# A change to a kernel

A Trainium2 kernel in raw Bass. Each change is traced through the code before it is run; then its result is given, and at the end why.

## The inputs

From the reference program:

~~~python
D_MODEL = 1024
BATCH = 1
SEQ = 512
DEPTH = 1
MIX_WIDTH = D_MODEL
N_BRANCH = 3
CONV_A_K = 3
CONF_K = 31
CHUNK = 128
SGU_HEADS = 8
SGU_HEAD_DIM = MIX_WIDTH // SGU_HEADS
D_FF = 4 * D_MODEL
EPS = 1e-6
IN_COLS = 3 * MIX_WIDTH + 2 * MIX_WIDTH + 2 * MIX_WIDTH + N_BRANCH * D_MODEL
SPLITS = tuple(int(s) for s in np.cumsum([MIX_WIDTH] * 7 + [D_MODEL] * 2))
kernel_name = "hybrid_conv_sgu_gated_block"
_drawn_inputs = setup_inputs
def setup_inputs(seed: int = 0) -> dict:
    key = jax.random.key(seed)
    ks = jax.random.split(key, 24)
    n = jax.random.normal
    f32 = jnp.float32
    def gain(k, shape):
        return 1.0 + 0.05 * n(k, shape, f32)
    return {
        "x": n(ks[0], (BATCH, SEQ, D_MODEL), f32),
        "norm_mix_pre": gain(ks[1], (DEPTH, D_MODEL)),
        "norm_mix_post": gain(ks[2], (DEPTH, D_MODEL)),
        "norm_ffn_pre": gain(ks[3], (DEPTH, D_MODEL)),
        "norm_ffn_post": gain(ks[4], (DEPTH, D_MODEL)),
        "w_in": n(ks[5], (DEPTH, D_MODEL, IN_COLS), f32) * D_MODEL ** -0.5,
        "conv_a_w": n(ks[6], (DEPTH, CONV_A_K, MIX_WIDTH), f32) * CONV_A_K ** -0.5,
        "conf_dw_w": n(ks[7], (DEPTH, CONF_K, MIX_WIDTH), f32) * CONF_K ** -0.5,
        "conf_dw_b": 0.02 * n(ks[8], (DEPTH, MIX_WIDTH), f32),
        "conf_ln_g": gain(ks[9], (DEPTH, MIX_WIDTH)),
        "conf_ln_b": 0.02 * n(ks[10], (DEPTH, MIX_WIDTH), f32),
        "sgu_ln_g": gain(ks[11], (DEPTH, MIX_WIDTH)),
        "sgu_ln_b": 0.02 * n(ks[12], (DEPTH, MIX_WIDTH), f32),
        "sgu_ws": n(ks[13], (DEPTH, SGU_HEADS, CHUNK, CHUNK), f32) * CHUNK ** -0.5,
        "sgu_b": 1.0 + 0.1 * n(ks[14], (DEPTH, SGU_HEADS, CHUNK), f32),
        "w_branch": n(ks[15], (DEPTH, N_BRANCH, MIX_WIDTH, D_MODEL), f32) * MIX_WIDTH ** -0.5,
        "w_out": n(ks[16], (DEPTH, D_MODEL, D_MODEL), f32) * D_MODEL ** -0.5,
        "w_ff1": n(ks[17], (DEPTH, D_MODEL, D_FF), f32) * D_MODEL ** -0.5,
        "w_ff2": n(ks[18], (DEPTH, D_FF, D_MODEL), f32) * D_FF ** -0.5,
    }
def setup_inputs(seed=0):
    import zlib
    import numpy as np
    out = dict(_drawn_inputs(seed))
    spreads = {}
    factors = {'conf_dw_b': 4.471,
     'conf_ln_g': 2.931,
     'conf_ln_b': 8.0,
     'sgu_ln_g': 4.687,
     'sgu_ln_b': 8.0}
    for name, (base, spread) in spreads.items():
        noise = np.random.default_rng([zlib.crc32(name.encode()), seed]).standard_normal(out[name].shape)
        drawn = base * np.exp(spread * noise) if base else spread * noise
        out[name] = __import__('jax').numpy.asarray(drawn.astype(out[name].dtype))
    for name, factor in factors.items():
        out[name] = (out[name] * factor).astype(out[name].dtype)
    return out
~~~

## The kernel

This version passes the check below. Parts that the changes do not touch are left out, as marked.

~~~python
from contextlib import ExitStack
import concourse.bass as bass
from concourse import mybir
F32 = mybir.dt.float32
F32R = mybir.dt.float32r
ALU = mybir.AluOpType
ACT = mybir.ActivationFunctionType
P = 128
D = 1024
SEQ = 512
KT = D // P
CH = SEQ // P
HALF = D // 2
CONV_A = 3
CONF_K = 31
PAD = CONF_K - 1
QUARTERS = 4
EPS = 1e-6
ROOT_D = 32
# ... lines 20 to 29 stand in the diff
COL_LN_G = COL_CONF_B + 1
COL_LN_B = COL_LN_G + 1
COL_SGU_G = COL_LN_B + 1
COL_SGU_B = COL_SGU_G + 1
COLS = COL_SGU_B + 1
ROW_MIX_PRE, ROW_MIX_POST, ROW_FFN_PRE, ROW_FFN_POST = range(4)
U_V = 0
U_MIX = U_V + 2 * CH
# ... lines 38 to 48 left out
SET_OF = {1: "11", 2: "12", 4: "22", 5: "22-21", 3: "21+12-11-22", 6: "21-22-11", 7: "11-21"}
# ... lines 50 to 70 left out
    _, f, product, h = piece_of(u)
# ... lines 72 to 74 left out
def ff_loads(u):
    many = sum(is_loaded(v) for v in earlier_in_slot(u))
# ... lines 77 to 83 left out
def source(u, added=False):
    q, f, product, h = piece_of(u)
# ... lines 86 to 88 left out
    at = 2 * (2 * k_half + n_half) if f == UP else CH * n_half + 2 * k_half
# ... lines 90 to 100 left out
    earlier = sum(2 * is_read(p, n) for p in range(q) for n in ORDER[DOWN])
# ... lines 102 to 108 left out
SQUARES = ((2, 0), (3, 0), (2, 1), (3, 1), (0, 1), (1, 1), (0, 0), (1, 0))
# ... lines 110 to 114 left out
BLOCKS = ((0, 0), (1, 0), (2, 0), (0, 1), (1, 1), (2, 1), (3, 0), (3, 1))
# ... lines 116 to 118 left out
class Count:
    def __init__(self, first, i=None, per=0):
        self.first, self.i, self.per = first, i, per
    def plus(self, n):
        return Count(self.first + n, self.i, self.per)
    def times(self, n, more=0):
        here = n * self.first + more
        return here if self.i is None else self.i * (n * self.per) + here
    @property
    def ring(self):
        return self.first % RING
    @property
    def raw(self):
        return self.first % RAW
# ... lines 133 to 139 stand in the diff
        def sb(name, shape, dt=F32):
            place[name] = -(-nc.sbuf_base // 32) * 32
            return ctx.enter_context(nc.sbuf_tensor(name, shape, dt))
        def over(name, shape, first, skip=0, dt=F32):
            return nc.alloc_sbuf_tensor_at(name, shape, dt, offset=place[first] + 4 * skip)
        def sem(name):
            return ctx.enter_context(nc.semaphore(name))
        raw = sb("raw", [P, RAW, D])
        w_hi = sb("w_hi", [P, RING, D], F32R)
        w_lo = sb("w_lo", [P, RING, D], F32R)
        b_hi = sb("b_hi", [P, KT, SEQ], F32R)
        b_lo = sb("b_lo", [P, KT, SEQ], F32R)
        a_hi = sb("a_hi", [P, KT, SEQ], F32R)
        a_lo = sb("a_lo", [P, KT, SEQ], F32R)
        c_hi = sb("c_hi", [P, KT, SEQ], F32R)
        c_lo = sb("c_lo", [P, KT, SEQ], F32R)
        wide = sb("wide", [P, CH * D])
        by_token = wide[:, :].rearrange("p (c n) -> p c n", c=CH)
# ... lines 158 to 160 left out
        row = [glu_flat[:, n * D:(n + 1) * D] for n in range(3)]
        weighted = glu_flat[:, 3 * D:4 * D]
        nrm = glu_flat[:, 0:KT * SEQ].rearrange("p (k t) -> p k t", k=KT)
        conf_flat = sb("conf", [P, KT * SEQ])
        conf = conf_flat[:, :].rearrange("p (k t) -> p k t", k=KT)
        resid = conf_flat[:, :].rearrange("p (c n) -> p c n", c=CH)
# ... lines 167 to 174 left out
        u_act = sb("u_act", [P, SEQ])
        y_s = sb("y_s", [P, SEQ])
        cols = sb("cols", [P, KT, COLS])
        ident = sb("ident", [P, P])
        mean_of = sb("mean_of", [P, P])
        ones = sb("ones", [P, P], F32R)
        bias = sb("bias", [P, P])
        bn = sb("bn", [P, CH, 2, 6])
        mv = sb("mv", [P, CH, 2])
        v_rstd = sb("v_rstd", [P, 2, CH])
        sumsq = sb("sumsq", [P, 6 * CH])
        meansq = sb("meansq", [P, 4 * CH])
# ... lines 187 to 192 stand in the diff
                 row[0], row[1], raw_d[:, 0, :], raw_d[:, 1, :]]
        def set_over(name, first, skip=0, many=4):
            return over(name, [P, many, CH, HALF_T], first, skip * D, dt=F32R)
        x_plain_hi, x_plain_lo = set_over("x_plain_hi", "b_hi"), set_over("x_plain_lo", "b_lo")
        x_diff_hi, x_diff_lo = set_over("x_diff_hi", "a_hi", 0, 3), set_over("x_diff_lo", "a_lo", 0, 3)
        h_hi, h_lo = set_over("h_hi", "c_hi"), set_over("h_lo", "c_lo")
        h22_hi, h22_lo = set_over("h22_hi", "a_hi", 3, 1), set_over("h22_lo", "a_lo", 3, 1)
# ... lines 200 to 207 left out
        def plain(name, first, skip=0):
            return over(name, [P, CH, HALF_T], first, skip * D)
        x_of = {"11": plain("x11", "b_hi", 3), "12": plain("x12", "b_lo", 3), "21": plain("x21", "y_a"),
                "22-21": plain("x22_21", "conf"), "21-22-11": plain("x_s2", "c_hi", 0),
                "21+12-11-22": plain("x_s4", "c_hi", 1), "11-21": plain("x_s3", "c_hi", 2)}
        h_of = {"22": plain("h22", "duo"), "21": plain("h21", "y_a"), "11": plain("h11", "conf", 0),
                "12": plain("h12", "conf", 1)}
        back = over("back", [P, CH, D], "b_hi")
        end = over("end", [P, 4, D], "b_lo")
        end_row = end[:, 0, :]
        last_weighted = {2: end[:, 1, :], 3: end[:, 2, :], 0: end[:, 3, :], 1: over("end_a", [P, D], "a_hi")}
        raw_loaded = [sem(f"raw_loaded{n}") for n in range(SLOTS)]
        summed = sem("summed")
# ... lines 221 to 227 stand in the diff
        w_hi_ready = sem("w_hi_ready")
        w_lo_ready = sem("w_lo_ready")
        unit_done = sem("unit_done")
        consts_ready = sem("consts_ready")
# ... lines 232 to 234 left out
        rstd_ready = sem("rstd_ready")
        normed = sem("normed")
        turned = sem("turned")
        act_hi_ready = sem("act_hi_ready")
        act_lo_ready = sem("act_lo_ready")
        v_ready = sem("v_ready")
# ... lines 241 to 302 left out
        def block_whole(engine, c, half, before, first_unit):
            if c < CH - 1:
                engine.wait_ge(block_done, before + BLOCKS.index((c, half)) + 1)
            else:
                engine.wait_ge(unit_done, first_unit + CH * (half + 1))
        block = ctx.enter_context(nc.Block())
        @block.sync
        def _(sp):
            def load(unit, slot):
                sp.dma_start(raw[:, slot, :], units_d[unit]).then_inc(raw_loaded[slot], 16)
# ... lines 313 to 327 stand in the diff
                    sp.wait_ge(w_lo_ready, i * RAW + (slot - RAW + 1))
                    load(i * RAW + slot, slot)
            def ff_load(q, f, product):
                for h in range(2):
                    u = ff_unit(q, f, product, h)
                    slot = ff_slot(u)
                    if earlier_in_slot(u) and slot < RAW:
                        sp.wait_ge(summed, sums_beside(q, f, h) - 2)
                    elif earlier_in_slot(u):
                        sp.wait_ge(w_lo_ready, earlier_in_slot(u)[-1] + 1)
                    elif slot < 2:
                        sp.wait_ge(w_lo_ready, u - RAW + 1)
                    elif slot < 4:
                        sp.wait_ge(spatial_done, KT)
                        sp.wait_ge(a_step, 3 * KT)
                        sp.wait_ge(s_step, 3 * KT)
                    elif slot < 6:
                        sp.wait_ge(y_c_lo, KT)
                    elif slot < 8:
                        sp.wait_ge(mixed_in, 4 * CH)
                    else:
                        sp.wait_ge(mixed_kept[CH - 2 + h], 16)
                        sp.wait_ge(sumsq_ready, 4 * CH)
                    sp.dma_start(slots[slot], units_d[source(u)]).then_inc(raw_loaded[slot], 16)
            def side_load(q, f):
                for h in range(2):
                    sp.wait_ge(w_lo_ready, ff_unit(q, f, 1, h) + 1)
# ... lines 355 to 359 left out
            for c in range(CH):
                if c == CH - 1:
                    ff_load(0, UP, 3)
                sp.wait_ge(mixed_in, 4 * c + 4)
                sp.dma_start(kept_d[c * P:(c + 1) * P, :], resid[:, c, :]).then_inc(mixed_kept[c], 16)
            side_load(0, UP)
            def behind_sums(q, f, product):
                u = ff_unit(q, f, product, 1)
                sp.wait_ge(raw_added[ff_slot(u)], sums_in_slot(u))
# ... lines 369 to 387 left out
            sp.wait_ge(unit_done, ff_unit(QUARTERS - 1, UP, 4, 1) + 1)
            for c in range(CH):
                sp.wait_ge(mixed_kept[c], 16)
            sp.dma_start(end_row, rows_d[ROW_FFN_POST:ROW_FFN_POST + 1, :].to_broadcast([P, D])
                         ).then_inc(end_row_loaded, 16)
            sp.dma_start(back[:, :, :], kept_d.rearrange("(c p) n -> p c n", p=P)).then_inc(back_loaded, 16)
            for n, c in enumerate(FINAL):
                for half in range(2):
                    sp.wait_ge(out_ready, 2 * n + half + 1)
                    w = slice(half * HALF, (half + 1) * HALF)
                    sp.dma_start(out_d[c * P:(c + 1) * P, w], by_token[:, c, w]).then_inc(out_stored, 16)
            sp.wait_ge(out_stored, 16 * 2 * CH)
        @block.gpsimd
        def _(pool):
            nc.gpsimd.memset(power[:, :], -0.5).then_inc(consts_ready, 1)
            nc.gpsimd.memset(ident[:, :], 0.0).then_inc(consts_ready, 1)
            nc.gpsimd.memset(mean_of[:, :], 1.0 / D).then_inc(consts_ready, 1)
            nc.gpsimd.memset(ones[:, :].bitcast(F32), 1.0).then_inc(consts_ready, 1)
            pool.wait_ge(consts_ready, 4)
            nc.gpsimd.affine_select(out=ident[:, :], in_=ident[:, :], compare_op=ALU.not_equal,
                                    fill=1.0, base=0, pattern=[[-1, P]],
                                    channel_multiplier=1).then_inc(consts_ready, 1)
            steps = 0
            def inverse_rms(n, column, second=None):
# ... lines 412 to 414 left out
                nc.gpsimd.tensor_scalar(meansq[:, n:n + 1], sumsq[:, column:column + 1], other, EPS,
                                        ALU.add, ALU.add).then_inc(meansq_step, 1)
# ... lines 417 to 434 left out
            nc.gpsimd.tensor_scalar(v_rstd[:, 0, :], mv[:, :, 1], 1.0, EPS, ALU.mult,
                                    ALU.add).then_inc(v_rstd_ready, 1)
# ... lines 437 to 444 left out
            for j in range(KT):
                pool.wait_ge(conf_tap, KT * (N_OWN + N_NEXT) + N_LATE * (j + 1))
                if j == 0:
                    pool.wait_ge(s_step, 3 * KT)
                    nc.gpsimd.tensor_copy(u_act[:, :], conf[:, j, :]).then_inc(chan_sum, 1)
                else:
                    pool.wait_ge(chan_sum, j)
                    nc.gpsimd.tensor_tensor(u_act[:, :], u_act[:, :], conf[:, j, :],
                                            ALU.add).then_inc(chan_sum, 1)
            for j in range(1, KT):
# ... lines 455 to 457 left out
                nc.gpsimd.tensor_tensor(nrm[:, 0, :], nrm[:, 0, :], nrm[:, j, :],
                                        ALU.add).then_inc(sq_sum, 1)
            def add_block(q, f, product, halves=(0, 1)):
                for h in halves:
                    u = ff_unit(q, f, product, h)
                    slot = ff_slot(u)
                    if is_loaded(u):
                        pool.wait_ge(raw_loaded[slot], ff_loads(u))
                    else:
                        pool.wait_ge(w_lo_ready, earlier_in_slot(u)[-1] + 1)
                    pool.dma_start(slots[slot], units_d[source(u, added=True)],
                                   accum_op=ALU.add).then_inc(raw_added[slot], 16)
# ... lines 470 to 490 left out
            for n, c in enumerate(FINAL):
                first = min(SQUARES.index((c, half)) for half in range(2))
                pool.wait_ge(sumsq_ready, 4 * CH + first + 1)
                nc.gpsimd.tensor_scalar(meansq[:, 3 * CH + n:3 * CH + n + 1],
                                        sumsq[:, 4 * CH + first:4 * CH + first + 1], EPS, 0.0,
                                        ALU.add, ALU.add).then_inc(meansq_step, 1)
        @block.scalar
        def _(act):
            def copy_hi(dst, src, scale=1.0):
                return nc.scalar.activation(dst, src, ACT.Copy, scale=scale)
            def split_hi(u, into=None, free=True):
                act.wait_ge(raw_loaded[u.raw], u.loads())
                if free and u.first >= RING:
                    act.wait_ge(unit_done, u.times(1, 1 - RING))
                copy_hi(w_hi[:, u.ring, :] if into is None else into,
                        raw[:, u.raw, :]).then_inc(w_hi_ready, 1)
            def ff_hi(u, into=None, free=True):
                slot = ff_slot(u)
                q, f, product, h = piece_of(u)
                if by_dma(u):
                    act.wait_ge(raw_added[slot], sums_in_slot(u))
                elif product == 7:
                    act.wait_ge(summed, sums_beside(q, f, h))
                else:
                    act.wait_ge(raw_loaded[slot], ff_loads(u))
                if free:
                    act.wait_ge(unit_done, u + 1 - RING)
                copy_hi(w_hi[:, u % RING, :] if into is None else into, slots[slot]).then_inc(w_hi_ready, 1)
            def after(u):
                act.wait_ge(unit_done, u.times(1, 1))
# ... lines 521 to 555 stand in the diff
                if j.first:
                    act.wait_ge(glu_ready, j.times(1))
                nc.scalar.activation(th, ps[:, 0, :], ACT.Tanh, scale=0.5).then_inc(th_ready, 1)
                split_hi(u.plus(RING))
                after(u.plus(1))
                split_hi(u.plus(1 + RING))
                act.wait_ge(cols_scaled, 1)
                act.wait_ge(glu_ready, j.times(1, 1))
                nc.scalar.activation(conf[:, tile, :], glu[:, tile, 0:SEQ], ACT.Identity,
                                     bias=cols[:, tile, COL_CONF_B:COL_CONF_B + 1],
                                     scale=cols[:, tile, COL_CONF:COL_CONF + 1]
# ... lines 567 to 570 left out
                nc.scalar.activation(v_tile[:, :, :], by_token[:, :, bass.ds(j.times(P), P)],
                                     ACT.Copy).then_inc(v_tile_ready, 1)
# ... lines 573 to 575 left out
                nc.scalar.activation(h_copy, ps[:, 2, :], ACT.Copy).then_inc(h_copied, 1)
# ... lines 577 to 582 left out
                nc.scalar.activation(y_a[:, :], prod[:, 0:SEQ], ACT.Copy,
                                     scale=cols[:, tile, COL_A:COL_A + 1]).then_inc(a_tap0, 1)
# ... lines 585 to 587 left out
                copy_hi(b_hi[:, tile, :], y_a[:, :]).then_inc(y_a_hi, 1)
# ... lines 589 to 591 left out
                nc.scalar.activation(u_act[:, :], ps[:, 5, :],
                                     ACT.Gelu_apprx_tanh).then_inc(u_ready, 1)
                split_hi(u.plus(5 + RING))
                act.wait_ge(s_step, j.times(3, 3))
                copy_hi(c_hi[:, tile, :], y_s[:, :]).then_inc(y_s_hi, 1)
# ... lines 597 to 601 left out
            def gate(u, n, b):
# ... lines 603 to 605 left out
                nc.scalar.activation(duo[:, b, :], ps[:, 2 * b, :], ACT.Tanh,
                                     scale=0.5).then_inc(gate_ready, 1)
# ... lines 608 to 619 left out
            for j in range(KT):
                u = Count(U_GATE + 2 * KT + 2 * j)
                gate(u, Count(KT + j), j % 2)
                if j in (2, 3):
                    for t in range(4 * (j - 2), 4 * (j - 1)):
                        act.wait_ge(centred, t + 1)
                        nc.scalar.activation(nrm[:, t, :], conf[:, t, :], ACT.Square).then_inc(squared, 1)
                if j == 5:
                    act.wait_ge(var_step, 2)
                    nc.scalar.activation(y_s[:, :], y_s[:, :], ACT.Sqrt).then_inc(conf_rstd, 1)
                behind_branch(u)
                for t in SILU_TILES.get(j, ()):
                    act.wait_ge(scaled, t + 1)
                    nc.scalar.activation(nrm[:, t, :], conf[:, t, :], ACT.Identity,
                                         bias=cols[:, t, COL_LN_B:COL_LN_B + 1],
                                         scale=cols[:, t, COL_LN_G:COL_LN_G + 1]).then_inc(affine, 1)
                    act.wait_ge(affine, t + 1)
                    nc.scalar.activation(conf[:, t, :], nrm[:, t, :], ACT.Tanh,
                                         scale=0.5).then_inc(silu_th, 1)
                for t in SILU_TILES.get(j, ()):
                    act.wait_ge(silu, t + 1)
                    copy_hi(b_hi[:, t, :], nrm[:, t, :], 0.5).then_inc(y_c_hi, 1)
            act.wait_ge(y_c_lo, KT)
            act.dma_start(resid[:, :, :], x_d.rearrange("(c p) n -> p c n", p=P)).then_inc(x_again, 16)
            for n, r in enumerate((ROW_MIX_POST, ROW_FFN_PRE)):
                act.dma_start(row[n], rows_d[r:r + 1, :].to_broadcast([P, D])).then_inc(rows_again, 16)
            with act.Fori(0, KT // 2) as i:
                for b in range(2):
# ... lines 648 to 652 left out
                    copy_hi(c_hi[:, j.times(1), :], merged[:, j.times(1), :], 0.5).then_inc(merged_hi, 1)
                    split_hi(u.plus(1 + RING))
            for n in range(CH):
                split_hi(Count(U_OUT + CH + n), resident(a_hi, n), free=False)
            def first_ff(units):
                for n in units:
                    act.wait_ge(unit_done, U_OUT + n + 1)
                    ff_hi(U_FF + n, free=False)
            def part(c):
# ... lines 662 to 668 stand in the diff
                        dst = x_of[name][:, :, part(c)]
                        nc.scalar.activation(dst, src, ACT.Copy).then_inc(x_copied, 1)
                        act.wait_ge(x_copied, 2 * c + g + 1)
                        copy_hi(xs_hi[name][:, :, part(c)], dst).then_inc(x_hi_ready, 1)
                    elif g == 0:
                        nc.scalar.activation(x_of["21"][:, :, part(c)], src, ACT.Copy).then_inc(x_copied, 1)
                    else:
                        copy_hi(xs_hi["22"][:, :, part(c)], src).then_inc(x_hi_ready, 1)
                if c >= 2:
# ... lines 678 to 682 left out
                    copy_hi(xs_hi["22-21"][:, :, part(c)], x_of["22-21"][:, :, part(c)]).then_inc(x_hi_ready, 1)
            def x_difference_hi(name, done):
                act.wait_ge(x_diff, done)
                copy_hi(xs_hi[name], x_of[name][:, :, :]).then_inc(x_hi_ready, 1)
# ... lines 687 to 708 left out
            def keep(q, product, name, h=None):
                bank = up_bank(q, product)
                if h is None:
                    dst, src = h_of[name][:, :, :], ps[:, bank:bank + 2, :]
                    src = src.rearrange("p b (e t) -> p (b e) t", e=2)
                else:
                    dst = h_of[name][:, 2 * h:2 * h + 2, :]
                    src = ps[:, bank + h, :].rearrange("p (e t) -> p e t", e=2)
                nc.scalar.activation(dst, src, ACT.Copy).then_inc(kept, 1)
            def rectify(q, n, name, sign):
                h = h_of[name][:, :, :]
                nc.scalar.activation(h, h, ACT.Relu, scale=sign).then_inc(rectified, 1)
                act.wait_ge(rectified, 4 * q + n)
                nc.scalar.activation(h, h, ACT.Square).then_inc(hidden, 1)
            def set_hi(q, name):
                copy_hi(hs_hi[name], h_of[SOURCE[name]][:, :, :]).then_inc(set_hi_ready, 1)
            for q in range(QUARTERS):
# ... lines 726 to 791 left out
                for product in ORDER[DOWN]:
# ... lines 793 to 802 left out
                    for n, (c, half) in enumerate(SQUARES):
# ... lines 804 to 810 left out
                        if (c, 1 - half) in SQUARES[:n]:
# ... lines 812 to 814 left out
                            nc.scalar.activation(rstd[:, last:last + 1], sumsq[:, 4 * CH + n:4 * CH + n + 1],
                                                 ACT.Sqrt, bias=meansq[:, last:last + 1]).then_inc(end_root, 1)
        @block.vector
        def _(dve):
            def lo(dst, src, hi, scale=None):
                if scale is None:
                    return nc.vector.tensor_tensor(dst, src, hi, ALU.subtract)
                return nc.vector.scalar_tensor_tensor(out=dst, in0=src, scalar=scale, in1=hi,
                                                      op0=ALU.mult, op1=ALU.subtract)
            def split_lo(u, into=None, hi=None):
                dve.wait_ge(w_hi_ready, u.times(1, 1))
                lo(w_lo[:, u.ring, :] if into is None else into, raw[:, u.raw, :],
                   w_hi[:, u.ring, :] if hi is None else hi).then_inc(w_lo_ready, 1)
            def ff_lo(u, into=None, hi=None):
                dve.wait_ge(w_hi_ready, u + 1)
                lo(w_lo[:, u % RING, :] if into is None else into, slots[ff_slot(u)],
# ... lines 831 to 854 stand in the diff
            def statistics(half):
                for c in range(CH):
                    dve.wait_ge(v_ready, half * CH + c + 1)
                    nc.vector.bn_stats(bn[:, c, half, :],
                                       by_token[:, c, half * HALF:(half + 1) * HALF]).then_inc(bn_ready, 1)
            for n in range(2 * CH):
# ... lines 861 to 866 stand in the diff
            dve.wait_ge(bn_ready, 2 * CH)
            for c in range(CH):
                nc.vector.bn_aggr(mv[:, c, :], bn[:, c, :, :]).then_inc(bn_ready, 1)
            dve.wait_ge(v_rstd_ready, 2)
            for c in range(CH):
                nc.vector.tensor_scalar(by_token[:, c, :], by_token[:, c, :], mv[:, c, 0:1],
                                        v_rstd[:, 1, c:c + 1], ALU.subtract, ALU.mult).then_inc(v_normed, 1)
# ... lines 874 to 876 left out
            def conf_taps(tile, first, many, before):
                for n in range(many):
# ... lines 879 to 881 left out
                    nc.vector.scalar_tensor_tensor(
                        out=conf[:, tile, :], in0=glu[:, tile, k:k + SEQ],
                        scalar=cols[:, tile, COL_CONF + k:COL_CONF + k + 1], in1=conf[:, tile, :],
                        op0=ALU.mult, op1=ALU.add).then_inc(conf_tap, 1)
            def mix_tile(u, j, b, first):
# ... lines 887 to 908 left out
                nc.vector.scalar_tensor_tensor(out=glu[:, tile, PAD:], in0=th, scalar=1.0,
                                               in1=ps[:, 1, :], op0=ALU.add,
                                               op1=ALU.mult).then_inc(glu_ready, 1)
# ... lines 912 to 919 left out
                nc.vector.tensor_tensor(prod[:, CONV_A - 1:], ps[:, 3, :], h_copy,
                                        ALU.mult).then_inc(prod_ready, 1)
# ... lines 922 to 924 left out
                for k in range(1, CONV_A):
                    if k > 1:
                        dve.wait_ge(a_step, j.times(3, k - 1))
                    nc.vector.scalar_tensor_tensor(
                        out=y_a[:, :], in0=prod[:, k:k + SEQ],
                        scalar=cols[:, tile, COL_A + k:COL_A + k + 1], in1=y_a[:, :],
                        op0=ALU.mult, op1=ALU.add).then_inc(a_step, 1)
                after(u.plus(4))
                dve.wait_ge(a_step, j.times(3, 2))
                nc.vector.tensor_tensor(y_a[:, :], ps[:, 4, :], y_a[:, :], ALU.mult).then_inc(a_step, 1)
# ... lines 935 to 937 left out
                lo(b_lo[:, tile, :], y_a[:, :], b_hi[:, tile, :]).then_inc(y_a_lo, 1)
# ... lines 939 to 941 left out
                nc.vector.scalar_tensor_tensor(out=bias[:, :], in0=ps[:, 7, 0:P],
                                               scalar=cols[:, tile, COL_SGU_B:COL_SGU_B + 1],
                                               in1=bs_row[:, b, :], op0=ALU.mult,
                                               op1=ALU.add).then_inc(s_step, 1)
                dve.wait_ge(s_step, j.times(3, 1))
                by_chunk = "p (c t) -> p c t"
                nc.vector.scalar_tensor_tensor(out=y_s[:, :].rearrange(by_chunk, c=CH),
# ... lines 949 to 951 left out
                                               op0=ALU.mult, op1=ALU.add).then_inc(s_step, 1)
                dve.wait_ge(u_ready, j.times(1, 1))
                dve.wait_ge(s_step, j.times(3, 2))
                nc.vector.tensor_tensor(y_s[:, :], y_s[:, :], u_act[:, :], ALU.mult).then_inc(s_step, 1)
                taps_own(3)
                dve.wait_ge(y_s_hi, j.times(1, 1))
                lo(c_lo[:, tile, :], y_s[:, :], c_hi[:, tile, :]).then_inc(y_s_lo, 1)
            for b in range(2):
                mix_tile(Count(U_MIX + PER_TILE * b), Count(b), b, first=b == 0)
            with dve.Fori(0, KT // 2 - 1) as i:
                for b in range(2):
                    mix_tile(Count(U_MIX + PER_TILE * (2 + b), i, 2 * PER_TILE), Count(2 + b, i, 2), b,
                             first=False)
# ... lines 965 to 1092 left out
            def sum_beside(q, f, h):
                slot = slots[slot_of(f, 7) + h]
# ... lines 1095 to 1097 left out
            def join(q, product, name, h=None):
                bank = up_bank(q, product)
                if h is None:
                    at, src = h_of[name][:, :, :], ps[:, bank:bank + 2, :].rearrange("p b (e t) -> p (b e) t", e=2)
                else:
                    at = h_of[name][:, 2 * h:2 * h + 2, :]
# ... lines 1104 to 1127 left out
            def finish(n, halves=(0, 1)):
                c = FINAL[n]
                scale = rstd[:, 3 * CH + n:3 * CH + n + 1]
# ... lines 1131 to 1134 left out
                for half in halves:
                    nc.vector.scalar_tensor_tensor(out=by_token[:, c, half_of(half)],
# ... lines 1137 to 1139 left out
                                                   op1=ALU.add).then_inc(out_ready, 1)
            for q in range(QUARTERS):
# ... lines 1142 to 1221 left out
                dve.wait_ge(set_lo_ready, len(H_ORDER) * q + 3)
                minus(h_of["11"], h_of["22"], h_of["11"]).then_inc(hidden_diff, 1)
                set_lo(q, "12")
                dve.wait_ge(hidden_diff, 4 * q + 3)
# ... lines 1226 to 1232 stand in the diff
                        add_product(q, product, 0)
                    if product == 3 and q < QUARTERS - 1:
                        sum_beside(q, DOWN, 1)
                    last_set = {1: "21+12-11-22", 2: "21-22-11", 3: "11-21"}.get(product)
# ... lines 1237 to 1277 left out
        def _(pe):
# ... lines 1279 to 1296 left out
            def token_block(c, piece, hi, low, right_hi, right_lo, bank):
                for n in range(2):
                    k = 2 * piece + n
                    t, w = slice(c * P, (c + 1) * P), slice(n * HALF, (n + 1) * HALF)
                    mm = products(bank, hi[:, k, t], low[:, k, t], right_hi[:, w], right_lo[:, w],
                                  k == 0, k == KT - 1)
                return mm
            def token_unit(u, piece, half, hi, low):
                ready(u)
                for c in range(CH):
                    mm = token_block(c, piece, hi, low, w_hi[:, u.ring, :], w_lo[:, u.ring, :],
                                     half * CH + c)
                mm.then_inc(unit_done, 1)
            def turn(n, c, banks):
                pe.wait_ge(normed, n + 1)
                for g in range(2):
                    for k in range(4):
                        at = (4 * g + k) * P
                        mm = nc.tensor.transpose(ps[:, banks + g, k * P:(k + 1) * P],
                                                 by_token[:, c, at:at + P], ident[:, :])
                    mm.then_inc(turned, 1)
            def resident_products(first_unit, hi, low, second_hi, second_lo, before_piece, between):
                for n, piece in BLOCK_PIECES:
                    c, half = BLOCKS[n]
                    u = Count(first_unit + half * CH + piece)
                    if c == 0:
                        ready(u)
                        if half == 0:
                            before_piece(piece)
                    w = ((w_hi[:, u.ring, :], w_lo[:, u.ring, :]) if half == 0 else
                         (resident(second_hi, piece), resident(second_lo, piece)))
                    mm = token_block(c, piece, hi, low, *w, 2 * c + half)
                    if c == CH - 1:
                        mm.then_inc(unit_done, 1)
# ... lines 1331 to 1339 stand in the diff
                                     start=True, stop=True)
# ... lines 1341 to 1358 stand in the diff
                    for n in range(PER_TILE):
                        channel_unit(Count(U_MIX + PER_TILE * b + n, i, 2 * PER_TILE), a_hi, a_lo, n)
                    pe.wait_ge(v_tile_ready, j.times(1, 1))
                    pe.wait_ge(ws_masked, j.times(1, 1))
                    nc.tensor.matmul(ps[:, 7, 0:P], ones[:, :].bitcast(F32), ws_raw[:, b, :], start=True, stop=True)
                    for c in range(CH):
                        mm = nc.tensor.matmul(ps[:, 6, c * P:(c + 1) * P], v_tile[:, c, :],
                                              ws_raw[:, b, :], start=True, stop=True)
                    mm.then_inc(spatial_done, 1)
            def pair(u, hi, low, b, whole=None):
# ... lines 1369 to 1375 left out
            for j in range(KT):
# ... lines 1377 to 1381 left out
                if j == 4:
                    pe.wait_ge(sq_sum, KT - 1)
                    nc.tensor.matmul(ps[:, 5, :], mean_of[:, :], nrm[:, 0, :], start=True,
                                     stop=True).then_inc(stat_done, 1)
            first_gate = Count(U_GATE + 4 * KT)
            channel_unit(first_gate, a_hi, a_lo, 0)
            channel_unit(first_gate.plus(1), b_hi, b_lo, 1, lambda k: pe.wait_ge(y_c_lo, k + 1))
            pair(first_gate.plus(2), b_hi, b_lo, 1)
            with pe.Fori(0, KT // 2 - 1) as i:
                for b in range(2):
                    pair(Count(U_GATE + 4 * KT + 4 + 2 * b, i, 4), b_hi, b_lo, b)
# ... lines 1393 to 1399 stand in the diff
                return product in ON_TOP_OF
            def up_unit(q, product, h, between=None):
                u = ff_unit(q, UP, product, h)
                hi, low = xs_hi[SET_OF[product]], xs_lo[SET_OF[product]]
                ready(Count(u))
                for e in range(2):
                    out = ps[:, up_bank(q, product) + h, e * HALF_T:(e + 1) * HALF_T]
                    free = on(product) or e == 1
                    for k in range(CH):
                        w = slice((CH * e + k) * P, (CH * e + k + 1) * P)
                        nc.tensor.matmul(out, w_hi[:, u % RING, w], hi[:, k, :], start=not free and k == 0,
                                         stop=False, skip_group_check=free)
                        nc.tensor.matmul(out, w_hi[:, u % RING, w], low[:, k, :], start=False, stop=False,
                                         skip_group_check=free)
                        mm = nc.tensor.matmul(out, w_lo[:, u % RING, w], hi[:, k, :], start=False,
                                              stop=k == CH - 1, skip_group_check=free)
                    if e == 0 and between:
                        between()
                mm.then_inc(unit_done, 1)
            def down_tile(q, product, t):
                hi, low = hs_hi[SET_OF[product]], hs_lo[SET_OF[product]]
                again = on(product) or (product == 2 and q > 0)
                at = slice(t * P, (t + 1) * P)
# ... lines 1423 to 1440 left out
            def down_bank_free(q, product, t):
                if product == 5 and t == 0:
                    pe.wait_ge(kept, 5 * q + 5)
                elif product == 1 and t == 0:
                    pe.wait_ge(rectified, 4 * q + 4)
                elif on(product):
                    pe.wait_ge(mlp_sum, sums_after(q, ON_TOP_OF[product], t))
            for q in range(QUARTERS):
                for product in ORDER[UP]:
                    for h in range(2):
# ... lines 1451 to 1457 stand in the diff
                        ready(Count(ff_unit(q, DOWN, product, h)))
                    pe.wait_ge(set_lo_ready, len(H_ORDER) * q + H_ORDER.index(SET_OF[product]) + 1)
                    down_bank_free(q, product, 0)
# ... lines 1461 to 1466 left out
def kernel(x, norm_mix_pre, norm_mix_post, norm_ffn_pre, norm_ffn_post, w_in, conv_a_w, conf_dw_w,
# ... lines 1468 to 1480 left out
        return np.stack([channel_units(p) for p in parts], axis=1).reshape(-1, P, D)
    units = [token_units(s_v), interleave(c_g, c_a, a_h, a_c, a_b, s_u), interleave(g_a, w_branch[0]),
             interleave(g_s, w_branch[2]), interleave(g_c, w_branch[1]), token_units(w_out)]
    for q in range(QUARTERS):
        up = w_ff1[:, q * D:(q + 1) * D].reshape(2, CH, P, 2, 2, 2, P)
        units += [up.transpose(0, 3, 4, 2, 5, 1, 6).reshape(-1, P, D), token_units(w_ff2[q * D:(q + 1) * D])]
    by_channel = np.concatenate([np.asarray(a)[0].reshape(-1, D) for a in
                                 (conv_a_w, conf_dw_w, conf_dw_b, conf_ln_g, conf_ln_b, sgu_ln_g, sgu_ln_b)])
    arrays = {
        "x_in": np.asarray(x)[0],
        "units_in": np.concatenate(units),
        "cols_in": by_channel.reshape(COLS, KT, P).transpose(2, 1, 0),
        "rows_in": np.concatenate([np.asarray(a) for a in
# ... lines 1494 to 1499 stand in the diff
    ins = [nc.dram_tensor(name, a.shape, F32, kind="ExternalInput").ap() for name, a in arrays.items()]
    out = nc.dram_tensor("y_out", (SEQ, D), F32, kind="ExternalOutput").ap()
    build(nc, *ins, out)
    result = run_bass_kernel_spmd(nc, [arrays], core_ids=[0])
    return result.results[0]["y_out"].reshape(1, SEQ, D)
~~~

## The check

Each version is built for the chip and then run in the instruction-level simulator with its race detector on. The run must end, and the outputs must be finite and agree with the reference within bounds. A version can fail by a data race, a semaphore race, a deadlock, NaN or inf, wrong values, a read of memory that it has not written, or a refusal by the build. The simulator fills memory that was never written with NaN and refuses most reads of bytes that still belong to an earlier tile.

## Change 1, to the kernel above

~~~diff
--- before.py
+++ after.py
@@ -20,10 +20,12 @@
 assert ROOT_D ** 2 == D
 RING = 4
 RAW = 2
-WARM, WARM_AGAIN = 20, 6
-V_BLOCKS = ((0, 0), (0, 1), (0, 2), (1, 0), (1, 1), (1, 2), (0, 3), (1, 3), (2, 0), (2, 1), (2, 2), (2, 3),
+WARM, WARM_AGAIN = 6, 6
+V_BLOCKS = ((0, 0), (0, 1), (1, 0), (1, 1), (0, 2), (1, 2), (2, 0), (2, 1), (0, 3), (1, 3), (2, 2), (2, 3),
             (3, 0), (3, 1), (3, 2), (3, 3))
-V_TURNS = {(0, 1): 1, (1, 2): 2, (2, 1): 3}
+V_TURNS = {(0, 0): 1, (1, 1): 2, (2, 1): 3}
+V_SCALES = (3, 1)
+A_BLOCKS = {3: (0,), 4: (1,), 5: (2, 3)}
 COL_A = 0
 COL_CONF = COL_A + CONV_A
 COL_CONF_B = COL_CONF + CONF_K
@@ -133,7 +135,7 @@
     def loads(self):
         here = 16 * (self.first // RAW + 1)
         return here if self.i is None else self.i * (16 * self.per // RAW) + here
-def build(nc, x_d, units_d, cols_d, rows_d, ws_d, bs_d, out_d):
+def build(nc, x_d, units_d, cols_d, rows_d, ws_d, bs_d, norm_d, out_d):
     kept_d = nc.dram_tensor("mixed_kept", (SEQ, D), F32, kind="Internal").ap()
     with ExitStack() as ctx:
         place = {}
@@ -187,6 +189,8 @@
         rstd = sb("rstd", [P, 4 * CH])
         power = sb("power", [P, CH])
         ps = ctx.enter_context(nc.psum_tensor("ps", [P, 8, 512], F32))
+        norm_cols = bias[:, 0:KT]
+        plain_x = nrm
         raw_v = over("raw_v", [P, 2, D], "v_tile")
         raw_d = over("raw_d", [P, 2, D], "conf", 2 * D)
         slots = [raw[:, 0, :], raw[:, 1, :], raw_v[:, 0, :], raw_v[:, 1, :], weighted, row[2],
@@ -221,7 +225,15 @@
         raw_added = [sem(f"raw_added{n}") for n in range(SLOTS)]
         x_loaded = [sem(f"x_loaded{n}") for n in range(CH)]
         x_again = sem("x_again")
-        rows_loaded = sem("rows_loaded")
+        norm_loaded = sem("norm_loaded")
+        x_turned_ready = sem("x_turned_ready")
+        scales_ready = sem("scales_ready")
+        scales_spread = sem("scales_spread")
+        scales_kept = sem("scales_kept")
+        x_summed = sem("x_summed")
+        x_scaled = sem("x_scaled")
+        a_hi_ready = sem("a_hi_ready")
+        a_lo_ready = sem("a_lo_ready")
         rows_again = sem("rows_again")
         cols_loaded = sem("cols_loaded")
         spatial_loaded = [sem(f"spatial_loaded{n}") for n in range(2)]
@@ -313,15 +325,16 @@
             def x_load(c):
                 sp.dma_start(resid[:, c, :], x_d[c * P:(c + 1) * P, :]).then_inc(x_loaded[c], 16)
             x_load(0)
-            sp.dma_start(row[0], rows_d[ROW_MIX_PRE:ROW_MIX_PRE + 1, :].to_broadcast([P, D])
-                         ).then_inc(rows_loaded, 16)
+            sp.dma_start(norm_cols, norm_d).then_inc(norm_loaded, 16)
             for slot in range(RAW):
                 load(slot, slot)
             x_load(1)
+            x_load(2)
             for slot in range(RAW):
                 sp.wait_ge(w_lo_ready, slot + 1)
                 load(RAW + slot, slot)
-                x_load(2 + slot)
+                if slot == 0:
+                    x_load(3)
             sp.dma_start(cols[:, :, :], cols_d).then_inc(cols_loaded, 16)
             with sp.Fori(2, U_FF // RAW) as i:
                 for slot in range(RAW):
@@ -521,35 +534,50 @@
             def sum_squares(n, src, dump):
                 nc.scalar.activation(dump, src, ACT.Square, scale=1 / ROOT_D,
                                      accum_out=sumsq[:, n:n + 1]).then_inc(sumsq_ready, 1)
-            def turned_hi(n, c, dst, banks):
-                for g in range(2):
-                    act.wait_ge(turned, 2 * n + g + 1)
-                    copy_hi(dst[:, 4 * g:4 * g + 4, c * P:(c + 1) * P],
-                            ps[:, banks + g, :].rearrange("p (k t) -> p k t", k=4)
-                            ).then_inc(act_hi_ready, 1)
-            for c in range(CH):
+            def turned_hi(c, first, many):
+                for k in range(first, first + many):
+                    act.wait_ge(x_turned_ready, KT * c + k + 1)
+                    nc.scalar.activation(c_hi[:, k, c * P:(c + 1) * P],
+                                         ps[:, 2 * c + k // 4, k % 4 * P:(k % 4 + 1) * P], ACT.Copy,
+                                         scale=norm_cols[:, k:k + 1]).then_inc(act_hi_ready, 1)
+            def squares(c):
                 act.wait_ge(x_loaded[c], 16)
-                sum_squares(c, resid[:, c, :].rearrange("p (b n) -> p b n", b=2),
-                            ps[:, 2 * c:2 * c + 2, :])
-                if c == 0:
-                    split_hi(Count(0))
-                elif c < CH - 1:
-                    split_hi(Count(c + 1))
-                    turned_hi(c, c, a_hi, 2 * c)
-                if c == 0:
-                    turned_hi(0, 0, a_hi, 0)
-                    split_hi(Count(1))
-            turned_hi(CH - 1, CH - 1, a_hi, 2 * (CH - 1))
+                act.wait_ge(x_turned_ready, KT * (c + 1))
+                sum_squares(c, resid[:, c, :], resid[:, c, :])
+            act.wait_ge(norm_loaded, 16)
+            turned_hi(0, 0, 4)
+            split_hi(Count(0))
+            turned_hi(0, 4, 4)
+            split_hi(Count(1))
+            turned_hi(1, 0, KT)
+            split_hi(Count(2))
+            squares(0)
+            turned_hi(2, 0, KT)
+            split_hi(Count(3))
+            squares(1)
+            squares(2)
+            turned_hi(3, 0, KT)
+            squares(3)
+            act.wait_ge(scales_spread, 1)
+            nc.scalar.activation(u_act[:, :], ps[:, CH, :], ACT.Copy).then_inc(scales_kept, 1)
+            def a_hi_block(m):
+                at = slice(2 * m, 2 * m + 2)
+                act.wait_ge(x_scaled, m + 1)
+                copy_hi(a_hi[:, at, :], plain_x[:, at, :]).then_inc(a_hi_ready, 1)
             for n in range(2 * CH):
                 u = Count(U_V + n)
                 after(u)
+                if n == CH - 1:
+                    act.wait_ge(rstd_ready, CH)
                 if n % CH == CH - 1:
                     half = n // CH
                     for c in range(CH):
                         nc.scalar.activation(by_token[:, c, half * HALF:(half + 1) * HALF],
-                                             ps[:, half * CH + c, :],
-                                             ACT.Gelu_apprx_tanh).then_inc(v_ready, 1)
+                                             ps[:, half * CH + c, :], ACT.Gelu_apprx_tanh,
+                                             scale=rstd[:, c:c + 1]).then_inc(v_ready, 1)
                 split_hi(u.plus(RING))
+                for m in A_BLOCKS.get(n, ()):
+                    a_hi_block(m)
             def mix_tile(u, j, b):
                 tile = j.times(1)
                 after(u)
@@ -662,7 +690,7 @@
                 return slice(c % 2 * P, (c % 2 + 1) * P)
             def x_turned(c):
                 for g in range(2):
-                    act.wait_ge(turned, 2 * (CH + c) + g + 1)
+                    act.wait_ge(turned, 2 * c + g + 1)
                     src = ps[:, 2 * c + g, :].rearrange("p (k t) -> p k t", k=CH)
                     if c < 2:
                         name = ("11", "12")[g]
@@ -831,24 +859,38 @@
                    w_hi[:, u % RING, :] if hi is None else hi).then_inc(w_lo_ready, 1)
             def after(u):
                 dve.wait_ge(unit_done, u.times(1, 1))
-            def turned_lo(n, c, hi, dst, banks):
-                for g in range(2):
-                    dve.wait_ge(act_hi_ready, 2 * n + g + 1)
-                    lo(dst[:, 4 * g:4 * g + 4, c * P:(c + 1) * P],
-                       ps[:, banks + g, :].rearrange("p (k t) -> p k t", k=4),
-                       hi[:, 4 * g:4 * g + 4, c * P:(c + 1) * P]).then_inc(act_lo_ready, 1)
-            dve.wait_ge(rows_loaded, 16)
+            def turned_lo(c, first, many):
+                for k in range(first, first + many):
+                    dve.wait_ge(act_hi_ready, KT * c + k + 1)
+                    t = slice(c * P, (c + 1) * P)
+                    lo(c_lo[:, k, t], ps[:, 2 * c + k // 4, k % 4 * P:(k % 4 + 1) * P], c_hi[:, k, t],
+                       norm_cols[:, k:k + 1]).then_inc(act_lo_ready, 1)
+            dve.wait_ge(norm_loaded, 16)
+            turned_lo(0, 0, 4)
+            split_lo(Count(0))
+            turned_lo(0, 4, 4)
+            split_lo(Count(1))
+            for c in range(1, CH):
+                turned_lo(c, 0, KT)
+                if c < CH - 1:
+                    split_lo(Count(c + 1))
+            dve.wait_ge(consts_ready, 5)
             for c in range(CH):
-                dve.wait_ge(x_loaded[c], 16)
                 dve.wait_ge(rstd_ready, c + 1)
-                nc.vector.scalar_tensor_tensor(out=by_token[:, c, :], in0=resid[:, c, :],
-                                               scalar=rstd[:, c:c + 1], in1=row[0], op0=ALU.mult,
-                                               op1=ALU.mult).then_inc(normed, 1)
-                if c < CH - 1:
-                    split_lo(Count(c + 1 if c else 0))
-                turned_lo(c, c, a_hi, a_lo, 2 * c)
-                if c == 0:
-                    split_lo(Count(1))
+                nc.vector.tensor_scalar(y_s[:, c * P:(c + 1) * P], ident[:, :], rstd[:, c:c + 1], None,
+                                        ALU.mult).then_inc(scales_ready, 1)
+            def scaled_block(m):
+                at = slice(2 * m, 2 * m + 2)
+                nc.vector.tensor_tensor(plain_x[:, at, :], c_hi[:, at, :], c_lo[:, at, :],
+                                        ALU.add).then_inc(x_summed, 1)
+                dve.wait_ge(x_summed, m + 1)
+                nc.vector.tensor_tensor(plain_x[:, at, :], plain_x[:, at, :],
+                                        u_act[:, :].unsqueeze(1).to_broadcast([P, 2, SEQ]),
+                                        ALU.mult).then_inc(x_scaled, 1)
+            def a_lo_block(m):
+                at = slice(2 * m, 2 * m + 2)
+                dve.wait_ge(a_hi_ready, m + 1)
+                lo(a_lo[:, at, :], plain_x[:, at, :], a_hi[:, at, :]).then_inc(a_lo_ready, 1)
             dve.wait_ge(cols_loaded, 16)
             taps = cols[:, :, COL_CONF:COL_CONF + CONF_K]
             nc.vector.tensor_scalar(taps, taps, 0.5, None, ALU.mult).then_inc(cols_scaled, 1)
@@ -861,6 +903,13 @@
                 u = Count(U_V + n)
                 after(u)
                 split_lo(u.plus(RING))
+                if n == CH - 1:
+                    dve.wait_ge(act_lo_ready, CH * KT)
+                    dve.wait_ge(scales_kept, 1)
+                for m in A_BLOCKS.get(n - 1, ()):
+                    a_lo_block(m)
+                for m in A_BLOCKS.get(n, ()):
+                    scaled_block(m)
                 if n == CH:
                     statistics(0)
             statistics(1)
@@ -1226,7 +1275,7 @@
                 dve.wait_ge(set_lo_ready, len(H_ORDER) * q + 4)
                 minus(h_of["12"], h_of["11"], h_of["12"]).then_inc(hidden_diff, 1)
                 if q == 0:
-                    dve.wait_ge(turned, 4 * CH)
+                    dve.wait_ge(turned, 2 * CH)
                 for n, product in enumerate(ORDER[DOWN]):
                     dve.wait_ge(tile_done, len(ORDER[DOWN]) * q + n + 1)
                     if is_read(q, product) and product != 5:
@@ -1331,9 +1380,15 @@
                     elif piece == CH - 1:
                         mm.then_inc(block_done, 1)
                     between(n, piece)
+            def turn_x(c):
+                pe.wait_ge(x_loaded[c], 16)
+                for k in range(KT):
+                    nc.tensor.transpose(ps[:, 2 * c + k // 4, k % 4 * P:(k % 4 + 1) * P],
+                                        resid[:, c, k * P:(k + 1) * P], ident[:, :]
+                                        ).then_inc(x_turned_ready, 1)
             def s_v_block(c, n):
                 u = Count(U_V + n)
-                return token_block(c, n, a_hi, a_lo, w_hi[:, u.ring, :], w_lo[:, u.ring, :], c)
+                return token_block(c, n, c_hi, c_lo, w_hi[:, u.ring, :], w_lo[:, u.ring, :], c)
             def keep_warm(many):
                 for _ in range(many):
                     nc.tensor.matmul(ps[:, 7, :], ones[:, :], ones[:, :].unsqueeze(1).to_broadcast([P, CH, P]),
@@ -1341,18 +1396,24 @@
             pe.wait_ge(consts_ready, 4)
             keep_warm(WARM)
             pe.wait_ge(consts_ready, 5)
-            turn(0, 0, 0)
+            turn_x(0)
             keep_warm(WARM_AGAIN)
             for c, n in V_BLOCKS:
-                pe.wait_ge(act_lo_ready, 2 * c + n // 2 + 1)
+                pe.wait_ge(act_lo_ready, max(KT * c + 2 * n + 2, 4))
                 ready(Count(U_V + n))
                 mm = s_v_block(c, n)
                 if c == CH - 1:
                     mm.then_inc(unit_done, 1)
                 if (c, n) in V_TURNS:
-                    turn(V_TURNS[c, n], V_TURNS[c, n], 2 * V_TURNS[c, n])
+                    turn_x(V_TURNS[c, n])
+                if (c, n) == V_SCALES:
+                    pe.wait_ge(scales_ready, CH)
+                    nc.tensor.matmul(ps[:, CH, :], ones[:, :].bitcast(F32), y_s[:, :], start=True,
+                                     stop=True).then_inc(scales_spread, 1)
+            pe.wait_ge(scales_kept, 1)
             for n in range(CH, 2 * CH):
-                token_unit(Count(U_V + n), n % CH, n // CH, a_hi, a_lo)
+                token_unit(Count(U_V + n), n % CH, n // CH, c_hi, c_lo)
+            pe.wait_ge(a_lo_ready, KT // 2)
             with pe.Fori(0, KT // 2) as i:
                 for b in range(2):
                     j = Count(b, i, 2)
@@ -1393,7 +1454,7 @@
             def turn_between(n, piece):
                 for c in range(CH - 1):
                     if (n, piece) == (BLOCKS.index((c, 1)) + 2, 1):
-                        turn(CH + c, c, 2 * c)
+                        turn(c, c, 2 * c)
             resident_products(U_OUT, c_hi, c_lo, a_hi, a_lo,
                               lambda piece: pe.wait_ge(merged_lo, 2 * piece + 2), turn_between)
             def on(product):
@@ -1451,7 +1512,7 @@
                         if q == 0 and h == 0:
                             pe.wait_ge(x_lo_ready, X_DONE[SET_OF[product]])
                         up_bank_free(q, product, h)
-                        up_unit(q, product, h, (lambda: turn(2 * CH - 1, CH - 1, 2 * (CH - 1)))
+                        up_unit(q, product, h, (lambda: turn(CH - 1, CH - 1, 2 * (CH - 1)))
                                 if (q, product, h) == (0, 2, 0) else None)
                 for product in ORDER[DOWN]:
                     for h in range(2):
@@ -1494,6 +1555,7 @@
                                    (norm_mix_pre, norm_mix_post, norm_ffn_pre, norm_ffn_post)]),
         "ws_in": np.asarray(sgu_ws)[0].transpose(0, 2, 1),
         "bs_in": np.asarray(sgu_b)[0],
+        "norm_in": np.asarray(norm_mix_pre)[0].reshape(KT, P).T,
     }
     arrays = {name: np.ascontiguousarray(a) for name, a in arrays.items()}
     nc = bacc.Bacc("TRN2", target_bir_lowering=False, num_devices=1)
~~~

### Trace

1. The diff, in order.
- WARM goes from 20 to 6. V_BLOCKS is reordered, V_TURNS moves, and V_SCALES and A_BLOCKS are new.
- `build` gains `norm_d`. `norm_cols` lies in `bias[:, 0:8]`, and `plain_x` is `nrm`, over `glu_flat`.
- `rows_loaded` goes. `norm_loaded`, `x_turned_ready`, `scales_*`, `x_summed`, `x_scaled`, `a_hi_ready` and `a_lo_ready` arrive.
- SP loads `norm_cols` instead of `row[0]`, and `x_load(2)` comes earlier.
- ACT: `turned_hi` now takes one 128-column slice at a time into `c_hi`. `squares` dumps in place in `resid`. The scale row goes to `u_act`, Gelu takes `scale=rstd`, and `a_hi_block` is added. `x_turned` rebases `turned`.
- DVE: `turned_lo` goes per slice into `c_lo`. Diagonals go into `y_s`; `scaled_block` and `a_lo_block` are added.
- PE: `turn_x` increments after each transpose. The s_v products use `c_hi`/`c_lo`, and a scale matmul writes bank 4. The later `turn` indices drop by CH.
- The host adds `norm_in`.

2. Algebra. `c_hi + c_lo` holds x times the norm gain, by channel. The V product lacks rstd, and Gelu applies `scale=rstd[:, c:c+1]` where partitions are tokens of chunk c. That is right for both halves. The wait `rstd_ready, CH` stands at n = 3, before the first Gelu. For `a`, column c*128+t of `y_s` holds rstd of token t on the diagonal, so the all-ones matmul spreads it over all partitions. The values agree.

3. Operands. ACT.Copy with a column scale already occurs (`scale=cols[:, tile, COL_A:COL_A + 1]`). `lo` with a scalar uses one PSUM input and one SBUF input, which is legal. `scaled_block` has two SBUF inputs from partition 0, and so does its broadcast of `u_act`. `norm_in` is reshape(8, 128).T, that is [128, 8], which matches `bias[:, 0:8]`. No SBUF tensor is added.

4. Can PE overwrite a transposed chunk before it is read?
- x0 lies in banks 0 and 1, x1 in 2 and 3, x2 in 4 and 5, x3 in 6 and 7. Block (c, n) writes bank c.
- (0,0) waits for `max(2, 4)` = 4, so all slices of bank 0 have been read.
- (1,0) waits for 10, past the 8 that frees bank 1.
- (2,0) waits for 18 and (3,0) for 26, both past 16.
- The scale matmul follows (3,1), whose wait is 28, past the 24 for bank 4. Unit 4 rewrites bank 4 only after `pe.wait_ge(scales_kept, 1)`.
- WAR is closed in every case.

5. Does the opening lock up?
- PE (0,0) needs w_lo 1. ACT gives hi 0 after four slices, and DVE follows.
- `turn_x(1)` follows (0,0), feeding `turned_hi(1)`. (0,2) needs unit 2, split after `turned_hi(1)` on both engines.
- `turn_x(2)` follows (1,1). `turn_x(3)` follows (2,1), whose wait is 20.
- (0,3) needs unit 3, split after `turned_hi(2)`/`turned_lo(2)`.
- `squares(3)` needs x_turned_ready 32, then rstd 4, scales_ready 4, and PE at (3,1). ACT waits for scales_spread and DVE has already gone on. No cycle appears.
- SP: load(2) after w_lo 1, x_load(3), load(3) after w_lo 2, then the loop starting at w_lo 3.

6. The a blocks.
- n = 3: DVE does split_lo(7), waits for act_lo_ready 32 and scales_kept, then scaled_block(0). ACT does split_hi(7) first, then waits for x_scaled 1.
- n = 4: a_lo_block(0), then scaled_block(1). n = 5: a_lo_block(1), then blocks 2 and 3. n = 6: a_lo_block(2) and (3).
- PE waits for a_lo_ready 4 = KT // 2. The counts meet, and the DVE read-after-write is closed by `dve.wait_ge(x_summed, m + 1)`.

7. Reused bytes. `squares` overwrites `resid` only after all eight transposes of that chunk. `bias` is rewritten by DVE in the mix stage, after it has waited for ACT's last use (act_hi_ready 32). `u_act` is rewritten by ACT after x_scaled 4. `y_s` was read by PE before scales_kept, on which DVE waited. `plain_x` shares bytes with the conv padding of `glu`; the lines that fill that padding, and whether any of them waits on `normed`, are left out, so nothing rests on them.

8. Who touches one PSUM bank at once? `turn_x` gives `.then_inc(x_turned_ready, 1)` after each 128-column transpose. The columns of k = 0 to 3 all lie in bank 2c. ACT waits only for `KT * c + k + 1`: with the value at 1 it reads bank 0, columns 0 to 127, while PE writes bank 0, columns 128 to 255, with no wait between. The bytes differ, but the bank and all four quadrants are the same.

9. Is that allowed? The Trainium skill's PSUM page says that two different engines in one bank and quadrant collide even at disjoint columns, that the hardware does not stall, and that PSUM has to be guarded by bank. The removed code did so: `turn` increments once per four transposes, and the old `turned_hi` took a whole bank. Nothing printed restores that for `turn_x`. For k = 0, PE has transposes 1 to 3 of that bank still to issue and waits for nobody.

10. The same on the read side. DVE waits for `act_hi_ready` of k + 1 and reads slice k of bank 2c while ACT, unblocked, reads slice k + 1 of that same bank. The old version put a whole bank between them: ACT on bank g + 1, DVE on bank g. This pair recurs for every chunk. The page counts read against read as a collision too.

11. Remaining places. The rebased `turned` counts agree: chunk c waits for 2c + g + 1, the last is 2 * CH = 8, and `turn(c, ...)` waits for normed c + 1, since the four early `normed` increments are gone.

12. Weighing. Waits, arithmetic and byte-level lifetimes hold in the printed lines. What stands is the unordered use of one PSUM bank by PE and ACT, and by ACT and DVE, from the first transposed chunk on. A detector that looks only at bytes would let it through, which leaves real doubt. With bank conflicts counted among the races, the forecast is a data race in bank 0 during `turn_x(0)`.

Verdict before the run: it fails with a data race (chance of passing: 42 in 100).

### Result

The version failed with a data race.

~~~text
PsumBankConflict: PSUM bank conflict (core 0): Activation READ(ps) and the earlier PE WRITE(ps) both use PSUM bank 0, partitions 0-31, and nothing orders them: the earlier instruction is PE instruction #10 and engine Activation is only synchronized with PE instructions through #7.
Prior Instruction I-4590 :  PE Matmult out=[dt.float32@ps_set+384:[[4096, 128], [1, 128]]] in=[dt.float32@ident_set:[[128, 128], [1, 128]], dt.float32@conf_set+384:[[4096, 128], [1, 128]]] start_tensor_calc=True stop_tensor_calc=True is_transpose=True tile_size=(128, 128) tile_position=(0, 0)  update:S[x_turned_ready]++1
Current Instruction I-571 : ACT Activation wait:S[x_turned_ready]>=1 out=[dt.float32r@c_hi_set:[[4096, 128], [1, 128]]] in=[dt.float32@ps_set:[[4096, 128], [1, 128]], 0, dt.float32@bias_set:[[128, 128], [1, 1]], 0] func=ActivationFunctionType.Copy  update:S[act_hi_ready]++1
~~~

## Trying a fix

Step 8 found this: PE #10 is the transpose k = 3 (`ps_set+384`) in bank 0, and ACT's `x_turned_ready` >= 1 covers only #7, k = 0. Step 10 names the ACT and DVE reads. Both waits must cover the four slices of a bank.

~~~diff
--- before.py
+++ after.py
@@ -537,5 +537,5 @@
             def turned_hi(c, first, many):
                 for k in range(first, first + many):
-                    act.wait_ge(x_turned_ready, KT * c + k + 1)
+                    act.wait_ge(x_turned_ready, KT * c + k // 4 * 4 + 4)
                     nc.scalar.activation(c_hi[:, k, c * P:(c + 1) * P],
                                          ps[:, 2 * c + k // 4, k % 4 * P:(k % 4 + 1) * P], ACT.Copy,
@@ -862,5 +862,5 @@
             def turned_lo(c, first, many):
                 for k in range(first, first + many):
-                    dve.wait_ge(act_hi_ready, KT * c + k + 1)
+                    dve.wait_ge(act_hi_ready, KT * c + k // 4 * 4 + 4)
                     t = slice(c * P, (c + 1) * P)
                     lo(c_lo[:, k, t], ps[:, 2 * c + k // 4, k % 4 * P:(k % 4 + 1) * P], c_hi[:, k, t],
~~~

ACT reads a bank only after its four transposes, and DVE only after ACT's four reads. The thresholds are 4 and 8 within a chunk, so `turned_hi(0, 0, 4)` still ends before `split_hi(Count(0))` and no cycle forms. PE's later writes keep their `act_lo_ready` waits. The remaining risk is a fault hidden behind the first, chiefly in the left-out lines that fill the padding of `glu`, whose bytes `plain_x` shares. Chance of passing: 80 in 100.

The patched version passed the check.

The run bears out the cause that the message names. The two new waits were run only together, so the run does not show what each hunk does alone, and the check runs in a simulator. It is a cure: the waits order the accesses to each bank. Given up is only the overlap inside one bank. The feared fault in the left-out `glu` padding did not appear.

## Why change 1 failed

The rule comes from the message and from the Trainium skill's PSUM page: two engines must be ordered per bank and quadrant, even at disjoint columns. Before the change, `turn` counted once per four transposes and each reader took a whole bank per count, which protected these lines.

A chip would be harmed where the accesses overlap: the page gives `PSUM_COLLISION`, status 1004 and mostly wrong data for colliding reads.

The trace in hindsight. The forecast was right, and by the true cause. Step 8 decided it, and step 9 supplied the rule and the per-bank count of `turn`. Step 9 lists `turn` under the removed code, which is loose: only its calls in the opening are removed, and `turn` still serves the later stages. One false number stands in step 4: "past the 24 for bank 4". Bank 4 holds x2 slices 0 to 3 and is free at act_lo_ready 20; 24 frees bank 5. The wait of 28 covers both, so the closure stands. The doubt in step 12 about a detector that sees only bytes is settled: it tracks banks. The ACT and DVE pair of step 10 was not named by the message, and the patched version orders it too. Step 7 left the `glu` padding open on left-out lines; the patched version changes nothing there and passed.

To carry over. Two accesses by different engines to one PSUM bank and quadrant need an order between them, whichever columns they touch, and reads against reads count too. When a change makes a semaphore count finer than a PSUM bank, such as one increment per 128-column transpose, check each wait against every access of another engine to that bank and quadrant, not only against the one that produced the bytes.
